# A change to a kernel

A Trainium2 kernel in raw Bass. Each change is traced through the code before it is run; then its result is given, and at the end why.

## The inputs

From the reference program:

~~~python
D_MODEL = 1024
BATCH = 1
SEQ = 256
DEPTH = 2
GLA_HEADS = 4
GLA_DK = 64
GLA_DV = 128
GLA_KEY = GLA_HEADS * GLA_DK
GLA_VAL = GLA_HEADS * GLA_DV
GATE_RANK = 16
GATE_NORMALIZER = 16.0
CHUNK = 64
CONV_CH = 512
CONV_WIDTH = 31
MIX_WIDTH = GLA_VAL + CONV_CH
IN_COLS = 2 * GLA_KEY + 2 * GLA_VAL + GATE_RANK + 2 * CONV_CH
D_FF = 2816
N_EXPERTS = 8
TOP_K = 2
N_DENSE = (DEPTH + 1) // 2
N_MOE = DEPTH // 2
EPS = 1e-6
kernel_name = "hybrid_gla_conformer_moe_trunk"
_drawn_inputs = setup_inputs
def setup_inputs(seed: int = 0) -> dict:
    key = jax.random.key(seed)
    ks = jax.random.split(key, 24)
    f32 = jnp.float32
    nrm = lambda k, s, sc: jax.random.normal(k, s, f32) * sc
    D = D_MODEL
    return {
        "x": jax.random.normal(ks[0], (BATCH, SEQ, D), f32),
        "ln1_w": 1.0 + nrm(ks[1], (DEPTH, D), 0.02),
        "w_in": nrm(ks[2], (DEPTH, D, IN_COLS), D ** -0.5),
        "w_gate_up": nrm(ks[3], (DEPTH, GATE_RANK, GLA_KEY), GATE_RANK ** -0.5),
        "b_gate": nrm(ks[4], (DEPTH, GLA_KEY), 0.1),
        "gla_norm_w": 1.0 + nrm(ks[5], (DEPTH, GLA_DV), 0.02),
        "conv_w": nrm(ks[6], (DEPTH, CONV_WIDTH, CONV_CH), CONV_WIDTH ** -0.5),
        "conv_b": nrm(ks[7], (DEPTH, CONV_CH), 0.02),
        "cn_w": 1.0 + nrm(ks[8], (DEPTH, CONV_CH), 0.02),
        "cn_b": nrm(ks[9], (DEPTH, CONV_CH), 0.02),
        "w_out": nrm(ks[10], (DEPTH, MIX_WIDTH, D), MIX_WIDTH ** -0.5),
        "ln2_w": 1.0 + nrm(ks[11], (DEPTH, D), 0.02),
        "wd_gate": nrm(ks[12], (N_DENSE, D, D_FF), D ** -0.5),
        "wd_up": nrm(ks[13], (N_DENSE, D, D_FF), D ** -0.5),
        "wd_down": nrm(ks[14], (N_DENSE, D_FF, D), D_FF ** -0.5),
        "w_router": nrm(ks[15], (N_MOE, D, N_EXPERTS), D ** -0.5),
        "we_gate": nrm(ks[16], (N_MOE, N_EXPERTS, D, D_FF), D ** -0.5),
        "we_up": nrm(ks[17], (N_MOE, N_EXPERTS, D, D_FF), D ** -0.5),
        "we_down": nrm(ks[18], (N_MOE, N_EXPERTS, D_FF, D), D_FF ** -0.5),
        "final_norm_w": 1.0 + nrm(ks[19], (D,), 0.02),
    }
def setup_inputs(seed=0):
    import zlib
    import numpy as np
    out = dict(_drawn_inputs(seed))
    spreads = {}
    factors = {}
    for name, (base, spread) in spreads.items():
        noise = np.random.default_rng([zlib.crc32(name.encode()), seed]).standard_normal(out[name].shape)
        drawn = base * np.exp(spread * noise) if base else spread * noise
        out[name] = __import__('jax').numpy.asarray(drawn.astype(out[name].dtype))
    for name, factor in factors.items():
        out[name] = (out[name] * factor).astype(out[name].dtype)
    return out
~~~

## The kernel

This version passes the check below. Parts that the changes do not touch are left out, as marked.

~~~python
from contextlib import ExitStack
import concourse.bass as bass
from concourse import mybir
F32 = mybir.dt.float32
F32R = mybir.dt.float32r
I32 = mybir.dt.int32
U8 = mybir.dt.uint8
ALU = mybir.AluOpType
ACT = mybir.ActivationFunctionType
AX = mybir.AxisListType.X
P = 128
UNIT = 2048
# ... lines 13 to 16 left out
NEG = -3.0e38
def trunk(nc, x, ln1_w, w_in, w_gate_up, b_gate, gla_norm_w, conv_w, conv_b, cn_w, cn_b, w_out,
          ln2_w, wd_gate, wd_up, wd_down, w_router, we_gate, we_up, we_down, final_norm_w, out):
    _, T, D = x.shape
    L, _, IN_COLS = w_in.shape
# ... lines 22 to 28 left out
    NE = w_router.shape[2]
    TT, KD, CT, KT = T // P, D // P, CH // P, KEY // P
    HALF = D // 2
# ... lines 32 to 41 left out
    N_MIX = N_IN + N_OUT
    CHUNKS = FF // 256
    N_FF = 3 * CHUNKS
    BASE = [0, N_MIX + N_FF]
    DENSE0 = N_MIX
    MOE0 = BASE[1] + N_MIX
# ... lines 48 to 76 left out
    with ctx:
        def sem(name):
            return ctx.enter_context(nc.semaphore(name))
        def on(stack):
            return lambda name, shape, dt=F32: stack.enter_context(nc.sbuf_tensor(name, shape, dt))
# ... lines 82 to 87 left out
        X = sb("X", [P, TT, D])
        t_hi = sb("t_hi", [P, KD, T], F32R)
        t_lo = sb("t_lo", [P, KD, T], F32R)
        lnw = sb("lnw", [P, D])
# ... lines 92 to 100 left out
        rt = sb("rt", [P, KD, NE])
        eps = sb("eps", [P, 1])
        ss = sb("ss", [P, TT])
        rstd = sb("rstd", [P, TT])
# ... lines 105 to 144 left out
        xT = [Difs[:].rearrange("p a k t -> p (a k t)"), att[:].rearrange("p r a i -> p (r a i)")]
# ... lines 146 to 174 left out
        before = se("before", [P, P])
        slot_no = se("slot_no", [P, P])
        s4.close()
        YB = ctx.enter_context(nc.psum_tensor("YB", [P, 4, 512], F32))
        WBS = ctx.enter_context(nc.psum_tensor("WBS", [P, 4, 512], F32))
        WB = [WBS[:, i, :] for i in range(4)]
        last_up_ready = [sem(f"last_up_ready{i}") for i in range(2)]
        raw_ready = [sem(f"raw_ready{i}") for i in range(RAW)]
        x_ready = [sem(f"x_ready{t}") for t in range(TT)]
        first_lnw_ready, first_lnw_turned, first_lnw_columns, first_lnw_spread = (sem(s) for s in (
            "first_lnw_ready", "first_lnw_turned", "first_lnw_columns", "first_lnw_spread"))
        rows_ready, lnw_ready = sem("rows_ready"), sem("lnw_ready")
        gr_ready, small_ready = sem("gr_ready"), sem("small_ready")
        hi_ready, lo_ready, unit_used = sem("hi_ready"), sem("lo_ready"), sem("unit_used")
        first_half_hi, first_half_lo = sem("first_half_hi"), sem("first_half_lo")
        pool_step, consts_ready, turned_rows, params_ready = sem("pool_step"), sem("consts_ready"), sem("turned_rows"), sem("params_ready")
        small_hi, small_lo, router_ready = sem("small_hi"), sem("small_lo"), sem("router_ready")
        squared, rooted, inverted, normed = sem("squared"), sem("rooted"), sem("inverted"), sem("normed")
        h_turned, t_hi_ready, t_lo_ready = sem("h_turned"), sem("t_hi_ready"), sem("t_lo_ready")
# ... lines 194 to 199 stand in the diff
        conv_step = [sem(f"conv_step{c}") for c in range(CT)]
        gate_abs, gate_exp, gate_ln, gate_min, gate_sub, cum_ready = (sem(s) for s in ("gate_abs", "gate_exp", "gate_ln", "gate_min", "gate_sub", "cum_ready"))
        qk_ready, v_ready = sem("qk_ready"), sem("v_ready")
        dif_ready, decay_ready, qkE_ready, level_done, level_read = (sem(s) for s in (
            "dif_ready", "decay_ready", "qkE_ready", "level_done", "level_read"))
        coarse_read = sem("coarse_read")
        o_done, o_squared, o_summed, o_rooted, o_inverted, og_ready, o_gated, o_turned, mix_hi, mix_lo = (sem(s) for s in (
            "o_done", "o_squared", "o_summed", "o_rooted", "o_inverted", "og_ready", "o_gated", "o_turned", "mix_hi", "mix_lo"))
        c_summed, c_centred, c_squared, c_varied, c_rooted, c_inverted, c_scaled, c_silu, c_hi, c_lo = (sem(s) for s in (
            "c_summed", "c_centred", "c_squared", "c_varied", "c_rooted", "c_inverted", "c_scaled", "c_silu", "c_hi", "c_lo"))
        dgate_ready, dact_ready, dT_hi_ready, dT_lo_ready = (sem(s) for s in ("dgate_ready", "dact_ready", "dT_hi_ready", "dT_lo_ready"))
        counts_done, xs_half_ready, xs_lo_half_ready = sem("counts_done"), sem("xs_half_ready"), sem("xs_lo_half_ready")
        y_half_done, end_hi, end_lo, end_scaled, end_root = (sem(s) for s in ("y_half_done", "end_hi", "end_lo", "end_scaled", "end_root"))
        d_turned = sem("d_turned")
        logits_done, route_step, lead_exp, choice_ready, places_done, meta_ready, lead_ready = (sem(s) for s in (
            "logits_done", "route_step", "lead_exp", "choice_ready", "places_done", "meta_ready", "lead_ready"))
        cur_ready, sel_ready, gathered, xs_hi_ready, xs_lo_ready = (sem(s) for s in (
            "cur_ready", "sel_ready", "gathered", "xs_hi_ready", "xs_lo_ready"))
        picked_ready = sem("picked_ready")
        egate_ready, eact_ready, eT_done, eT_hi_ready, eT_lo_ready = (sem(s) for s in (
            "egate_ready", "eact_ready", "eT_done", "eT_hi_ready", "eT_lo_ready"))
        y_hi_ready, y_lo_ready, scattered, quad_added, selT_done, selT_ready = (sem(s) for s in (
            "y_hi_ready", "y_lo_ready", "scattered", "quad_added", "selT_done", "selT_ready"))
        out_stored = sem("out_stored")
        h_stored, rows_ready_at, xg_ready, xg_turned = sem("h_stored"), sem("rows_ready_at"), sem("xg_ready"), sem("xg_turned")
        rows_taken = sem("rows_taken")
# ... lines 226 to 230 left out
        zeros_stored, y_stored, y_loaded, y_summed, dest_ready = (sem(s) for s in (
# ... lines 232 to 263 left out
        def _(sp):
# ... lines 265 to 269 left out
            for t in range(TT):
                sp.dma_start(X[:, t, :], x[0, P * t:P * (t + 1), :]).then_inc(x_ready[t], 16)
# ... lines 272 to 276 left out
            def load_mixer(l):
                for j, name in enumerate(ORDER[l]):
# ... lines 279 to 283 left out
                    if l == 0 and j == 1:
                        for layer in range(L):
                            small(layer)
                        sp.dma_start(pv_rows[L * NPV:L * NPV + KD, :], ln2_w[1].rearrange("(k p) -> k p", p=P)).then_inc(rows_ready, 16)
# ... lines 288 to 302 left out
            def load_expert(e, item):
                for u, (what, c, part) in enumerate(plan):
                    slot, _ = slot_use(MOE0 + u)
                    sp.wait_ge(unit_used, item * N_FF + (MOE0 + u - RAW + 1))
# ... lines 307 to 319 left out
            sp.wait_ge(unit_used, used(MOE0 - RAW))
# ... lines 321 to 328 left out
            for t in range(TT):
                sp.wait_ge(normed, 4 * TT + [1, 3][t])
                sp.dma_start(out[0, P * t:P * (t + 1), :], h[:, t, :]).then_inc(out_stored, 16)
            sp.wait_ge(out_stored, 16 * TT)
        norm_weights = [ln1_w[0], ln2_w[0], ln1_w[1], ln2_w[1], final_norm_w]
        @block.gpsimd
        def _(pool):
            steps = [0]
            def step(ins):
                steps[0] += 1
                ins.then_inc(pool_step, 1)
                pool.wait_ge(pool_step, steps[0])
# ... lines 341 to 362 left out
            for l in range(L):
                if l:
                    pool.wait_ge(added, 2 * TT)
                pool.memset(cu[:, :, 0:PAD], 0.0).then_inc(pads_ready, 1)
                pool.memset(att[:], 0.0).then_inc(pads_ready, 1)
                if l == 0:
                    pool.wait_ge(first_lnw_spread, 1)
                    pool.memset(lnw[:], 0.0).then_inc(pads_ready, 1)
                pool.wait_ge(h_turned, 8 * l + 4)
                pool.memset(qkE[0], 0.0).then_inc(pads_ready, 1)
                if l:
                    pool.wait_ge(pads_ready, 3 + 3 * l)
                    for k in range(2 * TT):
                        pool.dma_start(y_rows[1 + P * k:1 + P * (k + 1), :], att[:].rearrange("p r a i -> p (r a i)")).then_inc(zeros_stored, 16)
                pool.wait_ge(level_done, 9 * (l + 1))
                pool.dma_start(lnw[:], norm_weights[2 * l + 1].partition_broadcast(P)).then_inc(lnw_ready, 16)
                pool.wait_ge(normed, TT * (2 * l + 2))
                pool.dma_start(lnw[:], norm_weights[2 * l + 2].partition_broadcast(P)).then_inc(lnw_ready, 16)
            pool.wait_ge(added, 3 * TT)
            pool.affine_select(out=before[:], in_=ones[:], compare_op=ALU.is_gt, fill=0.0, base=0,
                               pattern=[[1, P]], channel_multiplier=-1).then_inc(consts_ready, 1)
            pool.iota(slot_no[:], pattern=[[1, P]], base=0, channel_multiplier=0,
                      allow_small_or_imprecise_dtypes=True).then_inc(consts_ready, 1)
            pool.iota(token_row[:], pattern=[[1, T]], base=0, channel_multiplier=0,
                      allow_small_or_imprecise_dtypes=True).then_inc(consts_ready, 1)
            pool.iota(mark[:, :, 0], pattern=[[P, TT]], base=0, channel_multiplier=1,
                      allow_small_or_imprecise_dtypes=True).then_inc(consts_ready, 1)
            for t in range(TT):
                pool.wait_ge(normed, 3 * TT + t + 1)
                pool.dma_start(h_rows[P * t:P * (t + 1), :], h[:, t, :]).then_inc(h_stored, 16)
            pool.wait_ge(zeros_stored, 16 * 2 * TT)
            pool.wait_ge(h_stored, 16 * TT)
            def fetch_rows(i):
                pool.wait_ge(rows_ready_at, i + 1)
                pool.sem_inc(rows_taken, 1)
                pool.indirect_dma_start(xg[:], None, h_rows[:, :], bass.IndirectOffsetOnAxis(rows_at[:, 0:1], 0)).then_inc(xg_ready, 16)
# ... lines 399 to 421 left out
        def _(act):
            def hi(n, item=None):
# ... lines 424 to 428 left out
                else:
                    act.wait_ge(raw_ready[slot], item * (16 * N_FF // RAW) + 16 * use)
                    if n - MOE0 in LAST_UNITS:
                        act.wait_ge(last_up_ready[LAST_UNITS.index(n - MOE0)], item * 16 + 16)
# ... lines 433 to 435 left out
            def preload(func):
                act.activation(idle[:, len(preloads):len(preloads) + 1], eps[:], func)
                preloads.append(func)
            def square(j, t, unread=None):
                act.activation(h[:, t, :] if unread is None else unread, X[:, t, :], ACT.Square, accum_out=ss[:, t:t + 1]).then_inc(squared, 1)
                act.wait_ge(squared, TT * j + t + 1)
                act.activation(rstd[:, t:t + 1], ss[:, t:t + 1], ACT.Sqrt, scale=1.0 / D, bias=eps[:]).then_inc(rooted, 1)
# ... lines 443 to 448 left out
            def seam(j):
                preload(ACT.Sqrt)
                for t in range(TT):
                    act.wait_ge(added, TT * (j - 1) + t + 1)
                    square(j, t)
                    turned(j, t)
            def after_unit(n):
                act.wait_ge(unit_used, used(n))
            def mixer(l):
# ... lines 458 to 551 left out
                for g in range(2):
                    after_unit(number_of(l, f"G{g}"))
                    act.activation(og[:, 512 * g:512 * (g + 1)], in_bank(f"G{g}"), ACT.Silu).then_inc(og_ready, 1)
# ... lines 555 to 586 left out
            act.dma_start(lnw[0:KD, 0:P], ln1_w[0].rearrange("(k p) -> k p", p=P)).then_inc(first_lnw_ready, 16)
            act.wait_ge(pool_step, 3)
            preload(ACT.Sqrt)
# ... lines 590 to 598 left out
            act.wait_ge(gr_ready, 16 * L)
            for l in range(L):
# ... lines 601 to 608 left out
            def dense_gate(c, n):
                after_unit(n)
                if c:
                    act.wait_ge(dact_ready, c)
                act.activation(dg[:], WB[c % 2][:], ACT.Silu).then_inc(dgate_ready, 1)
            def dense_turn(c, n_free):
                if n_free is not None:
                    after_unit(n_free)
# ... lines 617 to 636 left out
            seam(2)
            mixer(1)
            preload(ACT.Sqrt)
            for t in range(TT):
                act.wait_ge(added, TT * 2 + t + 1)
                square(3, t)
# ... lines 643 to 648 stand in the diff
                    [xs_half_ready, xs_hi_ready][g], 1)
            def xs_half(g, count):
                act.wait_ge(xg_turned, count)
                act.activation(xs_hi[:, 4 * g:4 * g + 4, :], WB[2 * g].rearrange("p (k j) -> p k j", k=4), ACT.Copy).then_inc(
                    [xs_half_ready, xs_hi_ready][g], 1)
# ... lines 654 to 660 stand in the diff
                    if u == 2 and prev is not None:
                        act.wait_ge(unit_used, i * N_FF + MOE0)
                        if stored:
                            if prev >= 2:
                                act.wait_ge(y_stored, 16 * (prev - 1))
                            act.activation(h[:, prev % 2, :], YB[:, 0:2, :].rearrange("p a c -> p (a c)"), ACT.Copy,
# ... lines 667 to 669 left out
                    if LAST_UP + 3 == u:
                        act.wait_ge(unit_used, i * N_FF + (MOE0 + LAST_UP + 1))
                        for g in range(2):
                            xs_half(g, i + 1)
                    for c in range(EC):
# ... lines 675 to 678 left out
                        if GATE_END[c] + 2 == u:
                            act.wait_ge(unit_used, i * N_FF + (MOE0 + GATE_END[c] + 1))
                            act.wait_ge(eact_ready, i * EC + (c + 1))
                            w = 512 if c < EC - 1 else 256
                            act.activation(eg[:, 0:w], WB[c % 2][:, 0:w], ACT.Silu).then_inc(egate_ready, 1)
            def next_two(i):
                for u in range(2):
                    hi(MOE0 + N_FF + u, i)
# ... lines 687 to 697 left out
            for half in range(2):
                if half:
                    act.wait_ge(unit_used, (last + 1) * N_FF + MOE0)
                else:
                    act.wait_ge(y_half_done, last + 1)
                act.activation(y_hi[:, HALF * half:HALF * (half + 1)], YB[:, half, :], ACT.Copy, scale=slot_gate[:]).then_inc(end_hi, 1)
            preload(ACT.Sqrt)
# ... lines 705 to 708 left out
            act.wait_ge(inverted, 5 * TT)
            act.activation(h[:, 1, HALF:], h[:, 1, HALF:], ACT.Copy, scale=rstd[:, 1:2]).then_inc(normed, 1)
        @block.vector
        def _(dve):
            def lo(n, item=None):
# ... lines 714 to 718 left out
                dve.tensor_tensor(w_lo[slot][:], raw[slot][:], w_hi[:, hi_slot(n), :].bitcast(F32), ALU.subtract).then_inc(lo_ready, 1)
            def normalize(j, t):
                m = TT * j + t + 1
                dve.wait_ge(rooted, m)
                dve.reciprocal(rstd[:, t:t + 1], rstd[:, t:t + 1]).then_inc(inverted, 1)
                dve.wait_ge(inverted, m)
                if j == 0:
                    dve.wait_ge(first_lnw_spread, 1)
                elif t == 0:
                    dve.wait_ge(lnw_ready, 16 * j)
                weights = lnw[:] if j else YB[:, 2:4, :].rearrange("p a c -> p (a c)")
                dve.scalar_tensor_tensor(out=h[:, t, :], in0=X[:, t, :], scalar=rstd[:, t:t + 1], in1=weights,
                                         op0=ALU.mult, op1=ALU.mult).then_inc(normed, 1)
            def turned(j, t):
                for g in range(2):
# ... lines 734 to 736 left out
                    dve.tensor_tensor(t_lo[dst], turn_bank(j, q).rearrange("p (k t) -> p k t", k=4), t_hi[dst].bitcast(F32),
                                      ALU.subtract).then_inc(t_lo_ready, 1)
            def residual(t):
                dve.tensor_tensor(X[:, t, :], X[:, t, :], YB[:, 2 * t:2 * t + 2, :].rearrange("p a c -> p (a c)"),
                                  ALU.add).then_inc(added, 1)
            def seam(j, n):
                dve.wait_ge(tile_done, j)
# ... lines 744 to 750 left out
            def after_unit(n):
                dve.wait_ge(unit_used, used(n))
            def mixer(l):
                b = BASE[l]
                def conv_input(g):
                    dve.wait_ge(cgate_ready, 2 * l + g + 1)
                    dve.wait_ge(pads_ready, 3 * (l + 1) + 1)
                    dve.tensor_tensor(cu[:, 2 * g:2 * g + 2, PAD:], cgate, in_bank(f"CA{g}").rearrange("p (c t) -> p c t", c=2),
                                      ALU.mult).then_inc(cu_ready, 1)
                done = [0]
                def conv(count):
                    for c, w in DVE_CONV[done[0]:done[0] + count]:
                        if w == 0:
                            dve.wait_ge(cu_ready, 2 * l + c // 2 + 1)
                            dve.tensor_scalar(acc[:, c, :], cu[:, c, 0:T], taps[:, l, 0, c:c + 1],
                                              pv[:, l, PV_CB + c:PV_CB + c + 1], ALU.mult, ALU.add).then_inc(conv_step[c], 1)
                        else:
                            dve.wait_ge(conv_step[c], STEPS[c] * l + w)
                            dve.scalar_tensor_tensor(out=acc[:, c, :], in0=cu[:, c, w:w + T], scalar=taps[:, l, w, c:c + 1],
                                                     in1=acc[:, c, :], op0=ALU.mult, op1=ALU.add).then_inc(conv_step[c], 1)
                    done[0] += count
                def differences(n):
# ... lines 773 to 778 left out
                    if s == P:
                        dve.tensor_tensor(Dif[:, :, 0:P], cum[:, :, P - 1:P].broadcast_to([P, KT, P]), cum[:, :, 0:P],
                                          ALU.subtract).then_inc(dif_ready, 1)
# ... lines 782 to 787 left out
                    dve.tensor_tensor(dst[:, :, s:], blocks[:, :, s:], ref, ALU.subtract).then_inc(dif_ready, 1)
                def halves(a, step, s):
                    return bass.AP(a.tensor, a.offset, [list(a.ap[0]), [step + s, 2], [2 * s, KT * T // (2 * s)], [1, s]])
                def decayed(n):
# ... lines 792 to 797 left out
                    dve.tensor_tensor(halves(qkE[n % 2], KT * T, s), halves(qk[:], KT * T, s), halves(Difs[:, n % 2], 0, s),
                                      ALU.mult).then_inc(qkE_ready, 1)
# ... lines 800 to 810 left out
                if l == 0:
                    dve.wait_ge(turned_rows, L + 1)
# ... lines 813 to 815 left out
                    dve.tensor_tensor(rt[:], rt_raw[:], YB[:, 2, ln_at:ln_at + KD].unsqueeze(2).broadcast_to([P, KD, NE]),
                                      ALU.mult).then_inc(router_ready, 1)
                    dve.tensor_copy(pv[:].rearrange("p l c -> p (l c)"),
                                    YB[:, 2, L * TAPS * CT:L * (TAPS * CT + NPV)]).then_inc(params_ready, 1)
# ... lines 820 to 836 left out
                dve.tensor_tensor(cum[:], cum[:], Difs[:, 0], ALU.subtract).then_inc(gate_sub, 1)
# ... lines 838 to 889 left out
                dve.tensor_reduce(o_ss[:], o_sq.rearrange("p (a c) -> p a c", c=DV), AX, ALU.add).then_inc(o_summed, 1)
                conv(4)
                dve.wait_ge(o_rooted, l + 1)
                dve.reciprocal(o_ss[:], o_ss[:]).then_inc(o_inverted, 1)
# ... lines 894 to 904 left out
                dve.scalar_tensor_tensor(out=t_lo[:, 0:HEADS, :].rearrange("p h t -> p (h t)"),
                                         in0=o_banks(0), scalar=pv[:, l, PV_GN:PV_GN + 1],
                                         in1=t_hi[:, 0:HEADS, :].rearrange("p h t -> p (h t)").bitcast(F32),
                                         op0=ALU.mult, op1=ALU.subtract).then_inc(mix_lo, 1)
# ... lines 909 to 912 left out
                dve.tensor_tensor(acc[:, 2, :], acc[:, 2, :], WB[3][:, T:2 * T], ALU.add).then_inc(conv_step[2], 1)
                for t in range(TT):
                    tok = slice(P * t, P * (t + 1))
                    dve.wait_ge(c_summed, TT * l + t + 1)
                    dve.scalar_tensor_tensor(out=acc[:, :, tok], in0=WB[SUM_BANK[t]][:, 0:P].unsqueeze(1).broadcast_to([P, CT, P]),
                                             scalar=-1.0 / CH, in1=acc[:, :, tok], op0=ALU.mult, op1=ALU.add).then_inc(c_centred, 1)
                lo(b + N_MIX)
                for t in range(TT):
                    tok = slice(P * t, P * (t + 1))
                    dve.wait_ge(c_rooted, TT * l + t + 1)
                    dve.reciprocal(c_rms[:, tok], c_rms[:, tok]).then_inc(c_inverted, 1)
                    dve.wait_ge(c_inverted, TT * l + t + 1)
                    dve.tensor_tensor(acc[:, :, tok], acc[:, :, tok], c_rms[:, tok].unsqueeze(1).broadcast_to([P, CT, P]),
                                      ALU.mult).then_inc(c_scaled, 1)
                for t in range(TT):
                    tok = slice(P * t, P * (t + 1))
                    dve.wait_ge(c_hi, TT * l + t + 1)
                    dve.tensor_tensor(t_lo[:, HEADS:HEADS + CT, tok], c_sq.rearrange("p (c t) -> p c t", c=CT)[:, :, tok],
                                      t_hi[:, HEADS:HEADS + CT, tok].bitcast(F32), ALU.subtract).then_inc(c_lo, 1)
                lo(b + N_MIX + 1)
            dve.wait_ge(first_lnw_turned, 1)
            dve.tensor_copy(lnw[:, P:P + KD], YB[:, 1, 0:KD]).then_inc(first_lnw_columns, 1)
            normalize(0, 0)
            normalize(0, 1)
            turned(0, 0)
            for half, made, ready in ((0, first_half_hi, first_half_lo), (1, hi_ready, lo_ready)):
                part = slice(UNIT // 2 * half, UNIT // 2 * (half + 1))
                dve.wait_ge(made, 1)
                dve.tensor_tensor(w_lo[0][:, part], raw[0][:, part], w_hi[:, hi_slot(0), part].bitcast(F32), ALU.subtract).then_inc(ready, 1)
            turned(0, 1)
            dve.wait_ge(small_hi, L)
            for l in range(L):
                dve.tensor_tensor(gr_lo[:, l], gr_raw[:, l], gr_hi[:, l].bitcast(F32), ALU.subtract).then_inc(small_lo, 1)
# ... lines 946 to 950 left out
            def dense_act(c, n):
                after_unit(n)
# ... lines 953 to 955 left out
                dve.tensor_tensor(dact[:], dg[:], WB[2 + c % 2][:], ALU.mult).then_inc(dact_ready, 1)
            def dense_turn(c):
                dve.wait_ge(dT_hi_ready, c + 1)
                dve.tensor_tensor(dT_lo[:, c % 2].rearrange("p f t -> p (f t)"), YB[:, 0, :] if c == 0 else dact[:],
                                  dT_hi[:, c % 2].rearrange("p f t -> p (f t)").bitcast(F32), ALU.subtract).then_inc(dT_lo_ready, 1)
# ... lines 961 to 971 left out
                dense_turn(c)
            while done < N_FF + 4:
                lo(d0 + done)
                done += 1
            seam(2, BASE[1] - 1)
            mixer(1)
# ... lines 978 to 998 stand in the diff
                ins.then_inc(route_step, 1)
                dve.wait_ge(route_step, steps[0])
            eq, score, first, l2, second, comb, chosen, place, over, rank = (rout[:, k] for k in range(1, 11))
            lead = rout[:, 12]
            top = rout[:, 13]
            prefer = rout[:, 14]
# ... lines 1005 to 1027 stand in the diff
                                          in1=chosen, op0=ALU.add, op1=ALU.mult))
            step(dve.tensor_scalar(place, place, -1.0, None, ALU.add))
# ... lines 1030 to 1035 stand in the diff
            step(dve.tensor_scalar(lead[:, :, 2], lead[:, :, 1], 1.0, None, ALU.add))
            step(dve.reciprocal(lead[:, :, 3], lead[:, :, 2]))
            step(dve.tensor_tensor(lead[:, :, 4], lead[:, :, 3], lead[:, :, 1], ALU.mult))
            step(dve.tensor_tensor(first, first, each(lead[:, :, 3:4]), ALU.mult))
            step(dve.tensor_tensor(second, second, each(lead[:, :, 4:5]), ALU.mult))
            step(dve.tensor_tensor(comb, first, second, ALU.add))
            dve.tensor_copy(mark[:, :, 2], dest_of[:, 0, :])
            dve.tensor_copy(mark[:, :, 1], comb[:, :, 0]).then_inc(cur_ready, 1)
            def select(item, count, plain=False):
# ... lines 1045 to 1049 left out
                for t in range(TT):
                    ins = dve.tensor_scalar(sel[:, t, :], slot_no[:], cur[:, t:t + 1], None, ALU.is_equal)
# ... lines 1052 to 1054 left out
            def turn_rows(i, stored):
                dve.wait_ge(picked_ready, i + 1)
                if stored:
# ... lines 1058 to 1062 left out
                else:
                    dve.wait_ge(y_hi_ready, i)
                    dve.tensor_scalar(selT[:], token_row[:], picked[:, 0:1], None, ALU.is_equal)
# ... lines 1066 to 1068 left out
            def y_part(count):
                dve.wait_ge(y_hi_ready, count)
                dve.scalar_tensor_tensor(out=y_lo, in0=YB[:, 0:2, :].rearrange("p a c -> p (a c)"), scalar=slot_gate[:],
                                         in1=y_hi.bitcast(F32), op0=ALU.mult, op1=ALU.subtract).then_inc(y_lo_ready, 1)
            def xs_part(count):
                for g, ready in enumerate((xs_half_ready, xs_hi_ready)):
                    half = slice(4 * g, 4 * g + 4)
                    dve.wait_ge(ready, count)
                    dve.tensor_tensor(xs_lo[:, half, :], WB[2 * g].rearrange("p (k j) -> p k j", k=4),
                                      xs_hi[:, half, :].bitcast(F32), ALU.subtract).then_inc([xs_lo_half_ready, xs_lo_ready][g], 1)
            def add_quad(r, count, bank):
# ... lines 1080 to 1082 left out
                dst = X[:, t, HALF * half:HALF * (half + 1)]
                dve.tensor_tensor(dst, dst, bank, ALU.add).then_inc(quad_added, 1)
            for g, ready in enumerate((xs_half_ready, xs_hi_ready)):
                half = slice(4 * g, 4 * g + 4)
                dve.wait_ge(ready, 1)
                dve.tensor_tensor(xs_lo[:, half, :], YB[:, 2 + g, :].rearrange("p (k j) -> p k j", k=4),
                                  xs_hi[:, half, :].bitcast(F32), ALU.subtract).then_inc([xs_lo_half_ready, xs_lo_ready][g], 1)
# ... lines 1090 to 1095 left out
            def sum_rows(piece):
                t, rank, half = piece // 4, piece // 2 % 2, piece % 2
                cs = slice(HALF * half, HALF * (half + 1))
                if piece % 4 == 0:
                    dve.wait_ge(y_loaded, 16 * 2 * (t + 1))
                dve.tensor_tensor(X[:, t, cs], X[:, t, cs], h[:, rank, cs], ALU.add).then_inc(y_summed, 1)
# ... lines 1102 to 1106 left out
            def tables(part):
# ... lines 1108 to 1114 left out
                if part in (1, 2):
                    table, values = (slot_of, place) if part == 1 else (gate_of, comb)
# ... lines 1117 to 1124 left out
                if part == 4:
                    step(dve.tensor_scalar(top[:, 0, 4:4 + EXTRA], top[:, 0, 4:4 + EXTRA], -1.0, float(NE), ALU.mult, ALU.add))
                    step(dve.tensor_scalar(meta[:, 1:1 + EXTRA], top[:, 0, 4:4 + EXTRA], float(NE - 1), None, ALU.min))
                    dve.tensor_scalar(meta[:, 0:1], rank[:, 0:1, NE - 1], float(NE - 1), None, ALU.add).then_inc(meta_ready, 1)
            def expert(i, prev, stored=True):
                for u in range(N_FF):
# ... lines 1131 to 1141 left out
                    for c in range(EC):
                        if TURN[c] + 2 == u:
                            dve.wait_ge(eT_hi_ready, i * EC + (c + 1))
                            w = 4 if c < EC - 1 else 2
                            dve.tensor_tensor(eT_lo[:, 0:w, :], YB[:, 3, 0:P * w].rearrange("p (f t) -> p f t", f=w),
                                              eT_hi[:, 0:w, :].bitcast(F32), ALU.subtract).then_inc(eT_lo_ready, 1)
                        if UP_END[c] + 2 == u:
                            dve.wait_ge(egate_ready, i * EC + (c + 1))
                            dve.wait_ge(unit_used, i * N_FF + (MOE0 + UP_END[c] + 1))
                            w = 512 if c < EC - 1 else 256
                            up = WB[2 + c % 2][:, 0:w] if c < EC - 1 else WB[c % 2][:, w:2 * w]
                            dve.tensor_tensor(eact[:, 0:w], eg[:, 0:w], up, ALU.mult).then_inc(eact_ready, 1)
# ... lines 1154 to 1176 left out
            for half in range(2):
                cols = slice(HALF * half, HALF * (half + 1))
                dve.wait_ge(end_hi, half + 1)
                dve.scalar_tensor_tensor(out=y_lo[:, cols], in0=YB[:, half, :], scalar=slot_gate[:], in1=y_hi[:, cols].bitcast(F32),
                                         op0=ALU.mult, op1=ALU.subtract).then_inc(end_lo, 1)
            for n, r in enumerate((0, 1, 2, 3)):
# ... lines 1183 to 1185 left out
                dve.tensor_tensor(dst, dst, WB[r], ALU.add).then_inc(quad_added, 1)
            dve.wait_ge(quad_added, last * 4 + 5)
            dve.tensor_tensor(h[:, 1, HALF:], X[:, 1, HALF:], lnw[:, HALF:], ALU.mult).then_inc(end_scaled, 1)
            normalize(4, 0)
            dve.wait_ge(rooted, 5 * TT)
            dve.reciprocal(rstd[:, 1:2], rstd[:, 1:2]).then_inc(inverted, 1)
            dve.wait_ge(inverted, 5 * TT)
            dve.scalar_tensor_tensor(out=h[:, 1, 0:HALF], in0=X[:, 1, 0:HALF], scalar=rstd[:, 1:2], in1=lnw[:, 0:HALF],
                                     op0=ALU.mult, op1=ALU.mult).then_inc(normed, 1)
        @block.tensor
        def _(pe):
# ... lines 1197 to 1249 left out
            def down_half(n, a_hi, a_lo, k0, t, first=False, last=False, between=None):
                hi, lo = (w.rearrange("p (k c) -> p k c", k=2) for w in unit(n))
                tok = slice(P * t, P * (t + 1))
                for k in range(2):
                    if k and between is not None:
                        between()
                    for a, w, s, e in ((a_hi, hi, True, False), (a_hi, lo, False, False), (a_lo, hi, False, True)):
                        for half in range(2):
                            ins = pe.matmul(YB[:, 2 * t + half, :], a[:, k0 + k, tok], w[:, k, HALF * half:HALF * (half + 1)],
                                            start=(first and k == 0 and s), stop=(last and k == 1 and e))
                if t == TT - 1:
                    ins.then_inc(unit_used, 1)
                elif last:
                    ins.then_inc(tile_done, 1)
            def down_unit(n, a_hi, a_lo, k0, first, between=None, late=None):
                hi, lo = (w.rearrange("p (k c) -> p k c", k=2) for w in unit(n))
                for k in range(2):
                    for t in range(TT):
                        tok = slice(P * t, P * (t + 1))
# ... lines 1269 to 1272 left out
                        for a, w, s in ((a_hi, hi, True), (a_hi, lo, False), (a_lo, hi, False)):
                            for half in range(2):
                                ins = pe.matmul(YB[:, 2 * t + half, :], a[:, k0 + k, tok], w[:, k, HALF * half:HALF * (half + 1)],
                                                start=(first and k == 0 and s), stop=False)
                ins.then_inc(unit_used, 1)
            def last_two(j, n, parts):
                for i, (a_hi, a_lo, k0) in enumerate(parts):
# ... lines 1280 to 1282 left out
                    elif i == 0:
                        pe.wait_ge(c_hi, TT * (j // 2) + 1)
                        pe.wait_ge(c_lo, TT * (j // 2) + 1)
                    down_half(n + i, a_hi, a_lo, k0, 0, last=(i == 1))
                if j != 2:
                    pe.wait_ge(c_hi, TT * (j // 2) + 2)
                    pe.wait_ge(c_lo, TT * (j // 2) + 2)
                if j == 3:
                    down_half(n, *parts[0], 1, between=lambda: turn_x(0, range(2)))
                    down_last(n + 1, *parts[1])
                    return
                for i, (a_hi, a_lo, k0) in enumerate(parts):
                    down_half(n + i, a_hi, a_lo, k0, 1, last=(i == 1), between=(lambda: turn_h(j, 0)) if i else None)
            def down_last(n, a_hi, a_lo, k0):
                hi, lo = (w.rearrange("p (k c) -> p k c", k=2) for w in unit(n))
# ... lines 1298 to 1304 stand in the diff
                                            start=False, stop=(k == 1 and a is a_lo))
                    ins.then_inc([half_done, unit_used][half], 1)
            def turn_x(t, halves):
                for g in halves:
                    if t and g == 0:
                        pe.wait_ge(half_added, 1)
                    else:
                        pe.wait_ge(added, 2 * TT + t + 1)
                    for k in range(4):
                        c0 = P * (4 * g + k)
                        ins = pe.transpose(turn_bank(3, 2 * t + g)[:, P * k:P * (k + 1)], X[:, t, c0:c0 + P], ident[:])
                    ins.then_inc(x_turned, 1)
            def logits(t, g):
                if (t, g) == (0, 0):
# ... lines 1319 to 1325 stand in the diff
                pe.wait_ge(normed, TT * j + t + 1)
                for g in range(2):
                    q = 2 * t + g
                    if q == 2 and j:
                        pe.wait_ge(t_lo_ready, 4 * j + 2)
                    for k in range(4):
                        ins = pe.transpose(turn_bank(j, q)[:, P * k:P * (k + 1)], h[:, t, P * (4 * g + k):P * (4 * g + k + 1)], ident[:])
# ... lines 1333 to 1336 left out
            def mixer(l):
# ... lines 1338 to 1358 left out
                def level(n):
# ... lines 1360 to 1368 left out
                    if n == 0:
                        pairs = [(hp, hp, slice(0, P), slice(P, T)) for hp in range(2)]
                    else:
                        pairs = [(2 * t + hp, hp, slice(P * t, P * (t + 1)), slice(P * t, P * (t + 1))) for t in range(TT) for hp in range(2)]
                    for place, hp, js, is_ in pairs:
                        for r in range(2):
                            rows = slice(DK * r, DK * (r + 1))
# ... lines 1376 to 1379 left out
                if l == 0:
# ... lines 1381 to 1385 left out
                    pe.transpose(YB[:, 1, 0:KD], lnw[0:KD, 0:P], ident[0:KD, 0:KD]).then_inc(first_lnw_turned, 1)
# ... lines 1387 to 1399 left out
                if l == 0:
                    pe.wait_ge(small_hi, L)
                    pe.wait_ge(small_lo, L)
# ... lines 1403 to 1477 left out
            def turn_params():
                pe.wait_ge(rows_ready, 16 * (6 * L + 1))
                for l in range(L):
                    n = TAPS * CT
                    pe.transpose(YB[:, 2, n * l:n * (l + 1)], tap_rows[0:n, l, :], ident[0:n, 0:n]).then_inc(turned_rows, 1)
                m = L * NPV + KD
                pe.transpose(YB[:, 2, L * n:L * n + m], pv_rows[0:m, :], ident[0:m, 0:m]).then_inc(turned_rows, 1)
# ... lines 1485 to 1492 left out
            for c in range(1, CHUNKS):
# ... lines 1494 to 1496 left out
                if c == 1:
                    pe.wait_ge(added, TT)
# ... lines 1499 to 1512 left out
            mixer(1)
            def unread(count):
                hi, _ = unit(MOE0, 0)
                for _ in range(count):
                    pe.matmul(WB[0], hi[:, 0:P], hi[:, 0:512], start=True, stop=True)
            turn_x(1, [0])
# ... lines 1519 to 1527 stand in the diff
            pe.matmul(WB[2][:, 0:NE], ones[:], ch[:, 0, :], start=True, stop=False)
            pe.matmul(WB[2][:, 0:NE], ones[:], ch[:, 1, :], start=False, stop=True).then_inc(counts_done, 1)
            unread(2)
            def gather(g, bank):
                for k in range(4):
                    cs = slice(P * (4 * g + k), P * (4 * g + k + 1))
                    for t in range(TT):
                        ins = pe.matmul(bank[:, P * k:P * (k + 1)], h[:, t, cs], sel[:, t, :], start=(t == 0), stop=(t == TT - 1))
                ins.then_inc(gathered, 1)
            def scatter(r, bank):
                t, half = divmod(r, 2)
                cs = slice(HALF * half, HALF * (half + 1))
                tok = slice(P * t, P * (t + 1))
                pe.matmul(bank, selT[:, tok], y_hi[:, cs], start=True, stop=False)
                pe.matmul(bank, selT[:, tok], y_lo[:, cs], start=False, stop=True).then_inc(scattered, 1)
            def pick(bank):
# ... lines 1544 to 1551 stand in the diff
            def expert(i, prev, stored=True):
                for u, (what, c, part) in enumerate(plan):
                    if u < 2:
                        pe.wait_ge([xs_half_ready, xs_hi_ready][u], i + 1)
                        pe.wait_ge([xs_lo_half_ready, xs_lo_ready][u], i + 1)
                    hi, lo = unit(MOE0 + u, i)
                    if what != "down":
                        k0 = 4 * (LAST_UNITS.index(u) if u in LAST_UNITS else part)
# ... lines 1560 to 1566 left out
                    else:
                        if part == 0:
# ... lines 1569 to 1571 left out
                        if u == N_FF - 1:
                            for half in range(2):
                                for k in range(2):
                                    for a, w in ((eT_hi, hi), (eT_hi, lo), (eT_lo, hi)):
                                        ins = pe.matmul(YB[:, half, :], a[:, k, :], w[:, k, HALF * half:HALF * (half + 1)],
# ... lines 1577 to 1579 left out
                        for k in range(2 if u < N_FF - 1 else 0):
                            f = 2 * part + k
                            first, last = c == 0 and f == 0, False
                            for a, w, s, e in ((eT_hi, hi, True, False), (eT_hi, lo, False, False), (eT_lo, hi, False, True)):
                                for half in range(2):
                                    ins = pe.matmul(YB[:, half, :], a[:, f, :], w[:, k, HALF * half:HALF * (half + 1)],
                                                    start=(first and s), stop=(last and e))
                    ins.then_inc(unit_used, 1)
                    if u in SCATTER and not stored:
# ... lines 1589 to 1601 left out
                    if u == PICK:
                        if not stored:
# ... lines 1604 to 1642 left out
~~~

## The check

Each version is built for the chip and then run in the instruction-level simulator with its race detector on. The run must end, and the outputs must be finite and agree with the reference within bounds. A version can fail by a data race, a semaphore race, a deadlock, NaN or inf, wrong values, a read of memory that it has not written, or a refusal by the build. The simulator fills memory that was never written with NaN and refuses most reads of bytes that still belong to an earlier tile.

## Change 1, to the kernel above

~~~diff
--- before.py
+++ after.py
@@ -194,6 +194,7 @@
         tile_done = sem("tile_done")
         added = sem("added")
         half_done, half_added, x_turned, xT_ready = sem("half_done"), sem("half_added"), sem("x_turned"), sem("xT_ready")
+        first_logits_done, half_normed = sem("first_logits_done"), sem("half_normed")
         gr_done, gr_copied, logit_done = (sem(s) for s in ("gr_done", "gr_copied", "logit_done"))
         cgate_ready, cu_ready, pads_ready = (sem(s) for s in ("cgate_ready", "cu_ready", "pads_ready"))
         diag_ready, diag_used = sem("diag_ready"), sem("diag_used")
@@ -643,6 +644,7 @@
             preload(ACT.Exp)
             act.wait_ge(lead_ready, 1)
             act.activation(rout[:, 12, :, 1], rout[:, 12, :, 0], ACT.Exp).then_inc(lead_exp, 1)
+            preload(ACT.Silu)
             for g in range(2):
                 act.wait_ge(gathered, g + 1)
                 act.activation(xs_hi[:, 4 * g:4 * g + 4, :], YB[:, 2 + g, :].rearrange("p (k j) -> p k j", k=4), ACT.Copy).then_inc(
@@ -654,7 +656,8 @@
             def y_part():
                 act.activation(y_hi, YB[:, 0:2, :].rearrange("p a c -> p (a c)"), ACT.Copy, scale=slot_gate[:]).then_inc(y_hi_ready, 1)
             def expert(i, prev, stored=True):
-                preload(ACT.Silu)
+                if not stored or i:
+                    preload(ACT.Silu)
                 for u in range(N_FF):
                     if u >= 2:
                         hi(MOE0 + u, i)
@@ -978,21 +981,6 @@
             def x_turn(q):
                 dve.wait_ge(x_turned, q + 1)
                 dve.tensor_copy(xT[q // 2][:, HALF * (q % 2):HALF * (q % 2 + 1)], turn_bank(3, q)).then_inc(xT_ready, 1)
-            dve.wait_ge(tile_done, 3)
-            residual(0)
-            x_turn(0)
-            x_turn(1)
-            normalize(3, 0)
-            for half in range(2):
-                if half:
-                    after_unit(MOE0 - 1)
-                else:
-                    dve.wait_ge(half_done, 1)
-                part = X[:, 1, HALF * half:HALF * (half + 1)]
-                dve.tensor_tensor(part, part, YB[:, 2 + half, :], ALU.add).then_inc([half_added, added][half], 1)
-            x_turn(2)
-            x_turn(3)
-            normalize(3, 1)
             steps = [0]
             def step(ins):
                 steps[0] += 1
@@ -1005,23 +993,50 @@
             wide = (P, TT, NE)
             def each(col):
                 return col.broadcast_to(list(wide))
+            def logit(t):
+                return YB[:, 1 - t, 0:NE]
+            def largest(t, values, k):
+                step(dve.tensor_reduce(top[:, t, k:k + 1], values, AX, ALU.max))
+                step(dve.scalar_tensor_tensor(out=score[:, t], in0=values, scalar=top[:, t, k:k + 1], in1=prefer[:, t],
+                                              op0=ALU.is_equal, op1=ALU.mult))
+                step(dve.tensor_reduce(top[:, t, 2 + k:3 + k], score[:, t], AX, ALU.max))
+            def first_choice(t):
+                largest(t, logit(t), 0)
+                step(dve.tensor_scalar(first[:, t], score[:, t], top[:, t, 2:3], None, ALU.is_equal))
+                step(dve.scalar_tensor_tensor(out=l2[:, t], in0=first[:, t], scalar=NEG, in1=logit(t), op0=ALU.mult, op1=ALU.add))
+            def second_choice(t):
+                largest(t, l2[:, t], 1)
+                return dve.scalar_tensor_tensor(out=chosen[:, t], in0=score[:, t], scalar=top[:, t, 3:4], in1=first[:, t],
+                                                op0=ALU.is_equal, op1=ALU.add)
+            dve.wait_ge(c_lo, TT * L)
             for e in range(NE):
                 ins = dve.memset(prefer[:, :, e:e + 1], float(NE - e))
             step(ins)
+            dve.wait_ge(tile_done, 3)
+            residual(0)
+            x_turn(0)
+            x_turn(1)
+            normalize(3, 0)
+            dve.wait_ge(half_done, 1)
+            dve.tensor_tensor(X[:, 1, 0:HALF], X[:, 1, 0:HALF], YB[:, 2, :], ALU.add).then_inc(half_added, 1)
+            dve.wait_ge(first_logits_done, 1)
+            first_choice(0)
+            after_unit(MOE0 - 1)
+            dve.tensor_tensor(X[:, 1, HALF:], X[:, 1, HALF:], YB[:, 3, :], ALU.add).then_inc(added, 1)
+            x_turn(2)
+            x_turn(3)
+            second_choice(0).then_inc(choice_ready, 1)
             dve.wait_ge(logits_done, 1)
-            lg = YB[:, 0, 0:TT * NE].rearrange("p (t e) -> p t e", t=TT)
-            def largest(values, k, onehot):
-                step(dve.tensor_reduce(top[:, :, k], values, AX, ALU.max))
-                step(dve.tensor_tensor(eq, values, each(top[:, :, k:k + 1]), ALU.is_equal))
-                step(dve.tensor_tensor(score, eq, prefer, ALU.mult))
-                step(dve.tensor_reduce(top[:, :, 2 + k], score, AX, ALU.max))
-                step(dve.tensor_tensor(onehot, score, each(top[:, :, 2 + k:3 + k]), ALU.is_equal))
-            largest(lg, 0, first)
-            step(dve.scalar_tensor_tensor(out=l2, in0=first, scalar=NEG, in1=lg, op0=ALU.mult, op1=ALU.add))
-            largest(l2, 1, second)
-            dve.tensor_tensor(chosen, first, second, ALU.add).then_inc(choice_ready, 1)
-            step(dve.tensor_tensor(lead[:, :, 5], top[:, :, 1], top[:, :, 0], ALU.subtract))
-            dve.tensor_tensor(lead[:, :, 0], lead[:, :, 5], rstd[:], ALU.mult).then_inc(lead_ready, 1)
+            first_choice(1)
+            second_choice(1).then_inc(choice_ready, 1)
+            def normalize_half(half, ready):
+                cs = slice(HALF * half, HALF * (half + 1))
+                dve.scalar_tensor_tensor(out=h[:, 1, cs], in0=X[:, 1, cs], scalar=rstd[:, 1:2], in1=lnw[:, cs],
+                                         op0=ALU.mult, op1=ALU.mult).then_inc(ready, 1)
+            dve.wait_ge(rooted, 3 * TT + 2)
+            dve.reciprocal(rstd[:, 1:2], rstd[:, 1:2]).then_inc(inverted, 1)
+            dve.wait_ge(inverted, 3 * TT + 2)
+            normalize_half(0, half_normed)
             dve.wait_ge(consts_ready, 6 + EXTRA)
             dve.wait_ge(places_done, 1)
             step(dve.scalar_tensor_tensor(out=place, in0=YB[:, 1, 0:TT * NE].rearrange("p (t e) -> p t e", t=TT), scalar=1.0,
@@ -1030,6 +1045,10 @@
             for t in range(TT):
                 ins = dve.tensor_scalar(sel[:, t, :], slot_no[:], place[:, t, 0:1], None, ALU.is_equal)
             ins.then_inc(sel_ready, 1)
+            normalize_half(1, normed)
+            step(dve.tensor_tensor(lead[:, :, 5], top[:, :, 1], top[:, :, 0], ALU.subtract))
+            dve.tensor_tensor(lead[:, :, 0], lead[:, :, 5], rstd[:], ALU.mult).then_inc(lead_ready, 1)
+            step(dve.tensor_tensor(second, chosen, first, ALU.subtract))
             step(dve.tensor_scalar(score, second, float(T), 1.0, ALU.mult, ALU.add))
             step(dve.tensor_tensor(dest_of[:].rearrange("p e t -> p t e"), score, each(mark[:, :, 0:1]), ALU.add))
             dve.wait_ge(lead_exp, 1)
@@ -1298,7 +1317,7 @@
                 for half in range(2):
                     if half:
                         logits(0, 0)
-                        logits(0, 1)
+                        logits(0, 1).then_inc(first_logits_done, 1)
                     for k in range(2):
                         for a, w in ((a_hi, hi), (a_hi, lo), (a_lo, hi)):
                             ins = pe.matmul(YB[:, 2 + half, :], a[:, k0 + k, P:T], w[:, k, HALF * half:HALF * (half + 1)],
@@ -1319,7 +1338,7 @@
                     pe.wait_ge(router_ready, 1)
                 pe.wait_ge(xT_ready, 2 * t + g + 1)
                 for k in range(4 * g, 4 * g + 4):
-                    ins = pe.matmul(YB[:, 0, NE * t:NE * (t + 1)], xT[t][:, P * k:P * (k + 1)], rt[:, k, :],
+                    ins = pe.matmul(YB[:, 1 - t, 0:NE], xT[t][:, P * k:P * (k + 1)], rt[:, k, :],
                                     start=(k == 0), stop=(k == KD - 1))
                 return ins
             def turn_h(j, t):
@@ -1519,9 +1538,9 @@
             turn_x(1, [1])
             logits(1, 0)
             logits(1, 1).then_inc(logits_done, 1)
-            unread(9)
+            unread(6)
             pe.wait_ge(consts_ready, 3 + EXTRA)
-            pe.wait_ge(choice_ready, 1)
+            pe.wait_ge(choice_ready, 2)
             ch = rout[:, 7]
             pe.matmul(YB[:, 1, 0:2 * NE], before[:], ch.rearrange("p t e -> p (t e)"), start=True, stop=False)
             pe.matmul(YB[:, 1, NE:2 * NE], ones[:], ch[:, 0, :], start=False, stop=True).then_inc(places_done, 1)
@@ -1544,8 +1563,10 @@
                 for t in range(TT):
                     ins = pe.matmul(bank[:, 0:3], sel[:, t, :], mark[:, t, :], start=(t == 0), stop=(t == TT - 1))
                 ins.then_inc(selT_done, 1)
+            pe.wait_ge(half_normed, 1)
             pe.wait_ge(sel_ready, 1)
             gather(0, YB[:, 2, :])
+            pe.wait_ge(normed, 3 * TT + TT)
             gather(1, YB[:, 3, :])
             pe.wait_ge(cur_ready, 1)
             pick(WB[1])
~~~

### Trace

1. Hunks in order.
- Two semaphores are added: `first_logits_done` and `half_normed`.
- ACT: `preload(ACT.Silu)` moves ahead of the first `xs_hi` copies, and `expert` skips its own when `stored` holds and `i` is 0.
- DVE: the seam-3 block is removed and rebuilt. The routing choice is now made per tile, with logits read from `YB[:, 1 - t, 0:NE]`. Row 1's normalization is split in halves, and `second`, `lead` are computed later.
- PE: `logits(0, 1)` increments `first_logits_done`. Logits of tile t go to bank 1 - t. `unread` goes from 9 to 6, and `choice_ready` is awaited at 2. `gather(0)` waits on `half_normed` and `gather(1)` on `normed` 8.

2. Are two more semaphores too many? The printed declarations come to roughly 150 with the hidden few, against the 256 on the core, of which some are reserved. There is likely room.

3. ACT preload. Does the column index of `idle` grow? One Silu preload is added, and the one in `expert(0, ..., stored=True)` disappears, so the total is equal as long as a stored call with i = 0 exists. Can `i` be a runtime value under Python `if`? `not stored` short-circuits the unstored calls. In stored calls `if prev >= 2` and `h[:, prev % 2, :]` already treat the item numbers as Python integers. The exact calls are left out. The preload writes only its own `idle` column from `eps`.

4. DVE start. `dve.wait_ge(c_lo, TT * L)` waits for 4. `c_lo` rises twice per layer in the two mixers, so it reaches 4 from DVE instructions already issued. The eight `memset`s of `prefer` cover disjoint columns, and `step(ins)` waits on the last; ScalarE/VectorE queues are strict FIFO as the Trainium skill's PSUM page states, so earlier ones are finished too. Could `rout` share bytes with something still read at this earlier time? Its allocation is left out. The printed wait orders the conv operands' last DVE use, and ACT's part through `c_hi`. Nothing printed places `rout` over `t_hi`, `t_lo` or a weight slot.

5. First tile's logits. `residual(0)` waits `tile_done` 3, reads banks 0 and 1, and makes `added` 5. PE's `turn_x(0, range(2))` waits for `added` 2*2+0+1 = 5. Then `x_turn(0)`, `x_turn(1)` make `xT_ready` 1 and 2. `logits(0, 0)` waits for 1 before it writes bank 1, hence after the residual read of that bank. The k = 0 matmul has start, k = 7 has stop, and between them nothing else starts in bank 1, so the accumulation bits survive.

6. DVE against `down_last`. PE order is: half 0 into bank 2, `half_done`, logits into bank 1, `first_logits_done`, half 1 into bank 3, `unit_used`. DVE order is: `normalize(3, 0)`, wait `half_done` 1, add bank 2, `half_added`, wait `first_logits_done` 1, `first_choice(0)` on bank 1, `after_unit(MOE0 - 1)`, add bank 3, `added` 6. While DVE reads bank 2 PE writes 1 or 3; while it reads bank 1 PE writes 3. What PE needs from DVE inside `down_last`, `xT_ready` 2 among it, is already given before `normalize(3, 0)`. `normalize(3, 0)` waits `rooted` 7, which ACT gives after `added` 5. There is no cycle.

7. `turn_x(1, [0])` waits only on `half_added`, so it can run while `first_choice(0)` is reading bank 1. Does `turn_bank(3, 2)` lie in bank 1? The body of `turn_bank` is left out. In the old code tile 0's logits lived in bank 0 across these transposes, which rules out bank 0 only. No printed line puts a turn bank in bank 1. This remains an unseen condition, not a finding.

8. Tile 1. `turn_x(1, [1])` waits `added` 6, and `x_turn(2)`, `x_turn(3)` raise `xT_ready` to 3 and 4. `logits(1, 0)` writes bank 0 after 3. Bank 0 was last read by `residual(0)`, and `second_choice(0)` reads only SBUF. `logits_done` 1 gates `first_choice(1)`. Its bank 0 read overlaps `unread(6)`, which writes `WB[0]`, a different bank from any of YB.

9. Choice arithmetic, with trip t = 0, k = 0. `top[:, 0, 0:1]` is the maximum. `score[:, 0] = (values == top) * prefer`, with prefer 8..1. `top[:, 0, 2:3]` is the best preference, at least 1, so zero entries never match and `first` is one-hot. `l2 = first * NEG + logit` is finite. For k = 1 columns 1 and 3 are written. `chosen = (score == top3) + first`, two ones at distinct experts. Each dependent pair goes through `step`, which the Vector page's stale-read warning requires. Operands: at most one PSUM tensor per instruction, and the scalars are `[P, 1]`. Shapes are `[P, 8]` throughout.

10. `chosen` has no step. Its two writes increment `choice_ready` to 1 and 2. PE waits 2, then writes bank 1 with a new start; the last DVE read of bank 1 was in `first_choice(0)`, long stepped. `places_done` 1 returns to DVE before `place` and before `second = chosen - first`. The order therefore holds, and `first` is scaled only afterwards. `second` is written before its first reader, `score`.

11. Norm of row 1. ACT's `square(3, 1)` waits `added` 6 and gives `rooted` 8; DVE waits 3*2+2 = 8. The reciprocal makes `inverted` 8, waited before `normalize_half(0, half_normed)`. ACT's scratch write to `h[:, 1, :]` precedes `rooted` 8, so it is ordered before both halves. `lnw_ready` 48 was awaited at t = 0 in `normalize(3, 0)`.

12. `normed` is 7 after tile 0 and 8 after half 1. Pool overwrites `lnw` on `normed` 8, and copies `h[:, 1, :]` to DRAM on 3*2+1+1 = 8. Does 8 cover half 0? Half 0 was issued earlier on the same FIFO engine and its completion precedes half 1's. Later totals such as `4 * TT + [1, 3][t]` keep their values because `half_normed` is separate.

13. Gather. `gather(0)` reads columns 0..511 of both rows, covered by `half_normed` 1 (row 0's `normed` 7 is earlier in the same queue), and `sel`, covered by `sel_ready`. `gather(1)` reads columns 512..1023 after `normed` 8. Banks 2 and 3 were last read by the two X additions, before `choice_ready` 2. DVE reaches `normalize_half(1, normed)` without needing `gathered`, so there is no circular wait.

14. `lead`. `top` columns are stepped; `rstd[:, 0:1]` and `[:, 1:2]` have both been awaited through `inverted`. `lead_ready` lets ACT write column 1, and DVE waits `lead_exp` 1 before reading it. ACT reaches this before waiting on `gathered`, and PE's gathers do not depend on the exponential. `cur_ready` follows. No cycle is formed, and `mark` column 0 is covered by `consts_ready` 6 + EXTRA.

15. Weighing. Every printed count agrees, and every new read has a writer awaited. The riskiest new access is DVE's read of bank 1 for tile 0's logits during PE's further work; `dve.wait_ge(first_logits_done, 1)` orders the data, and `choice_ready` 2 orders the overwrite. What remains unseen is the placement of `turn_bank(3, 2)` and `rout`. The forecast is a pass.

Verdict before the run: it passes the check (chance of passing: 85 in 100).

### Result

The version deadlocked.

~~~text
DeadlockException: Deadlock detected!
simulate(): machine quiescent with 10 timeline(s) still parked — deadlock:
  Core 0: ACT waits for DVE, DVE waits for PL, PL waits for ACT.
  The program has branches, so an instruction said to be still to come may never run.
  Core 0: ACT is stuck at I-1866 (Activation, kernel.py:646): lead_ready (Sem215) is 0 and must be >= 1. DVE I-4199 (TensorTensor, kernel.py:1050) would add 1, but comes 7 instructions after I-4189, where DVE is stuck.
  Core 0: DVE is stuck at I-4189 (EventSemaphore, just before kernel.py:1042): consts_ready (Sem129) is 5 and must be >= 9. PL I-1084 (TensorScalarAffineSelect, kernel.py:383) would add 1, but comes 1 instruction after I-1082, where PL is stuck; 3 more instructions would add to it.
  Core 0: PL is stuck at I-1082 (DMACopy, kernel.py:381): normed (Sem138) is 7 and must be >= 8. ACT I-3273 (Activation, kernel.py:713) would add 1, but comes 840 instructions after I-1866, where ACT is stuck; 3 more instructions would add to it.
  Core 0: PE is stuck at I-8794 (EventSemaphore, just before kernel.py:1545): consts_ready (Sem129) is 5 and must be >= 6. PL I-1084 (TensorScalarAffineSel
~~~

## Trying a fix

Three engines wait in a ring. ACT needs `lead_ready` 1, seven DVE instructions ahead. DVE needs `consts_ready` 9 but sees 5. Pool needs `normed` 8 but sees 7, at the last `lnw` reload, where `TT * (2 * l + 2)` is 8. The select and three iotas that lift `consts_ready` from 5 to 9 follow that wait. The change put `normalize_half(1, normed)`, the eighth increment, behind DVE's `consts_ready` wait. PE's cut line likewise shows 5 against 6. The simulator names ACT's final `normed` increment, but DVE's comes first. The repair must produce the constants without `normed` 8, while `lnw` must still not be overwritten before it. Moving only the last reload behind the iotas does both and keeps the split normalization. The `h_rows` copies follow the constants too.

~~~diff
--- before.py
+++ after.py
@@ -378,6 +378,7 @@
                 pool.wait_ge(level_done, 9 * (l + 1))
                 pool.dma_start(lnw[:], norm_weights[2 * l + 1].partition_broadcast(P)).then_inc(lnw_ready, 16)
-                pool.wait_ge(normed, TT * (2 * l + 2))
-                pool.dma_start(lnw[:], norm_weights[2 * l + 2].partition_broadcast(P)).then_inc(lnw_ready, 16)
+                if l < L - 1:
+                    pool.wait_ge(normed, TT * (2 * l + 2))
+                    pool.dma_start(lnw[:], norm_weights[2 * l + 2].partition_broadcast(P)).then_inc(lnw_ready, 16)
             pool.wait_ge(added, 3 * TT)
             pool.affine_select(out=before[:], in_=ones[:], compare_op=ALU.is_gt, fill=0.0, base=0,
@@ -389,4 +390,6 @@
             pool.iota(mark[:, :, 0], pattern=[[P, TT]], base=0, channel_multiplier=1,
                       allow_small_or_imprecise_dtypes=True).then_inc(consts_ready, 1)
+            pool.wait_ge(normed, TT * 2 * L)
+            pool.dma_start(lnw[:], norm_weights[2 * L].partition_broadcast(P)).then_inc(lnw_ready, 16)
             for t in range(TT):
                 pool.wait_ge(normed, 3 * TT + t + 1)
~~~

Pool now needs only `added` 6, which DVE gives before its `consts_ready` wait, so 6 and 9 are reached, then `places_done` and `normed` 8. Both `lnw` increment totals stay. The new risk is that the constants are written before `normed` 8, beside the norm and `x_turn` work; likely their bytes are free by `added` 6. A race in the unseen placement of `turn_bank(3, 2)` or `rout` could still show. A pass is likelier. Chance of passing: 80 in 100.

The patched version passed the check.

The patched version passed, so Pool's constants no longer depend on `normed` 8; it was not run on a chip. The patch cures the fault and gives up only the last `lnw` reload's place ahead of them. "Three engines wait in a ring" is false: Pool and DVE form the ring, and ACT and PE wait on it from outside. "The repair must produce the constants without `normed` 8" is too strong: `normalize_half(1, normed)` ahead of DVE's `consts_ready` wait would also break the ring (not run). "Pool now needs only `added` 6" leaves out Pool's earlier waits, such as `level_done` 18 and `normed` 4, already met. The freed bytes rest on left-out lines.

## Why change 1 failed

The rule that decides the case comes from the code and the message: while a queue is blocked on a semaphore, it issues none of the increments behind that wait. Before the change `normalize(3, 1)` stood ahead of DVE's `dve.wait_ge(consts_ready, 6 + EXTRA)`, so Pool's last reload got its count first. The Trainium skill's page on debugging hangs lists unsatisfiable semaphore waits as a cause, so a chip would hang too (not run).

The trace in hindsight. Step 12 met the deciding line, "Pool overwrites `lnw` on `normed` 8", and checked only data order. It never read on in Pool's program to the four `consts_ready` increments behind that wait. Step 13 then closed with "DVE reaches `normalize_half(1, normed)` without needing `gathered`, so there is no circular wait". That tested one semaphore and skipped `dve.wait_ge(consts_ready, 6 + EXTRA)`, printed as context above the new call.

Step 14 took `consts_ready` 6 + EXTRA as satisfied and wrote "No cycle is formed". Step 10's "`places_done` 1 returns to DVE" skipped PE's own `pe.wait_ge(consts_ready, 3 + EXTRA)`, which needs an increment behind the same Pool wait. Step 15's forecast of a pass fell with them. Its "Every printed count agrees" is true of the values, which the patched version keeps; the order was wrong, and its list of what remained unseen left that out.

The printed code sufficed. EXTRA was not needed: DVE reads `slot_no` soon after its `consts_ready` wait, and the iota that writes `slot_no` stands behind Pool's wait, so a wait that guards that read cannot pass first.

Step 2's "roughly 150" is an unchecked estimate. The message numbers `lead_ready` Sem215, so it cannot serve as a measured margin, though this version did reach simulation.

To carry over. When a change moves an increment behind a wait, take every other engine that awaits that increment and read on past its wait, following further engines that wait on it in turn. If the wait now ahead of the moved increment cannot be met without an increment found there, the engines deadlock.
